# A change to a kernel

A Trainium2 kernel in raw Bass. Each change is traced through the code before it is run; then its result is given, and at the end why.

## The inputs

From the reference program:

~~~python
D_MODEL = 1024
BATCH = 1
SEQ = 1024
DEPTH = 1
DEC_BATCH = 1
DEC_SEQ = 64
PAST_LEN = 512
CHUNK = 64
HEAD_DIM = 64
WINDOW = 128
BAND_CHUNKS = WINDOW // CHUNK
N_HEADS_A = 8
N_KV_A = 2
GROUP_A = N_HEADS_A // N_KV_A
N_HEADS_B = 8
N_BUCKETS = 32
MAX_DISTANCE = 128
Q_BLOCK = 128
D_FF = 2816
PLE_DIM = 256
EPS = 1e-6
NEG = -1e30
A_WIDTH = N_HEADS_A * HEAD_DIM
B_WIDTH = N_HEADS_B * HEAD_DIM
IN_WIDTHS = (A_WIDTH, N_KV_A * HEAD_DIM, N_KV_A * HEAD_DIM, B_WIDTH, B_WIDTH, B_WIDTH, N_HEADS_B)
IN_WIDTH = sum(IN_WIDTHS)
kernel_name = 'chunk_streaming_swa_fox_hybrid_step'
~~~

The reference program's inputs, by name, type and shape:

~~~text
x_prompt: float32 [1, 1024, 1024]
x_sample: float32 [1, 64, 1024]
cache_a_k: float32 [1, 1, 128, 2, 64]
cache_a_v: float32 [1, 1, 128, 2, 64]
cache_b_k: float32 [1, 1, 512, 8, 64]
cache_b_v: float32 [1, 1, 512, 8, 64]
cache_b_logf: float32 [1, 1, 512, 8]
p_prompt: float32 [1, 1, 1024, 256]
p_sample: float32 [1, 1, 64, 256]
ffn1_norm: float32 [1, 1024]
ffn1_w_in: float32 [1, 1024, 5632]
ffn1_w_out: float32 [1, 2816, 1024]
mix_norm: float32 [1, 1024]
w_in: float32 [1, 1024, 2312]
b_forget: float32 [1, 8]
q_norm_a: float32 [1, 64]
k_norm_a: float32 [1, 64]
q_norm_b: float32 [1, 64]
k_norm_b: float32 [1, 64]
sink_a: float32 [1, 8]
rel_bias: float32 [32, 8]
w_branch_a: float32 [1, 512, 1024]
w_branch_b: float32 [1, 512, 1024]
w_branch_gate: float32 [1, 1024, 2048]
w_out: float32 [1, 1024, 1024]
ffn2_norm: float32 [1, 1024]
ffn2_w_in: float32 [1, 1024, 5632]
ffn2_w_out: float32 [1, 2816, 1024]
ple_norm: float32 [1, 1024]
w_ple_gate: float32 [1, 1024, 1024]
w_ple_proj: float32 [1, 256, 1024]
~~~

## The kernel

This version passes the check below. Parts that the changes do not touch are left out, as marked.

~~~python
from contextlib import ExitStack
import itertools
import math
import numpy as np
import concourse.bass as bass
from concourse import mybir
F32 = mybir.dt.float32
F32R = mybir.dt.float32r
ALU = mybir.AluOpType
ACT = mybir.ActivationFunctionType
AX = mybir.AxisListType
P = 128
D_MODEL, D_FF, PLE_DIM = 1024, 2816, 256
SEQ, DEC, PAST, WINDOW = 1024, 64, 512, 128
TOK = SEQ + DEC
# ... lines 16 to 20 left out
CH = [(0, 364), (364, 364), (728, 360)]
CW = 364
NCH = len(CH)
FF_GROUPS = D_FF // (2 * P)
PAIRS = 4
QB = SEQ // P
KEYS_S = PAST + DEC
REL = 3 * P
FROW = SEQ + KEYS_S
BANKS = 6
W_RING = 3
WARM_UP = 14
FINAL_SPLITS = {0: 1, 12: 2, 18: 3}
STAT_STEPS = {2: (0, 1), 3: (2,)}
U_FFN = FF_GROUPS * 6
E_GROUP = 4 * NCH + 8 * NCH
E_FFN = FF_GROUPS * E_GROUP
U_MIX = 3 + PAIRS + 3 * PAIRS
E_MIX = 2 * NCH
# ... lines 40 to 46 stand in the diff
H_FFN = FF_GROUPS * 2 * NCH
H_MERGE = KD * NCH
MIX_UNITS = [("ka", 0, 1), ("va", 0, 2), ("qa", 0, 3), ("f", 0, 0), ("qa", 1, 4), ("qa", 2, 5), ("kb", 0, 8),
# ... lines 50 to 55 stand in the diff
    items = []
    for t in range(PAIRS):
        for bs in ((0, 1), (2, 3), (4, 5), (6, 7), (QB,)):
            parts, values = [], []
            for i, b in enumerate(bs):
                at = 256 * i
                if b == QB:
                    keys = [("cache", 0, WINDOW, 0), ("new", SEQ, DEC, WINDOW)]
                    vals = [("cache", 0, P, 0), ("new", QB, DEC, P)]
                elif b == 0:
                    keys, vals = [("new", 0, P, 0)], [("new", 0, P, 0)]
                else:
                    keys = [("new", (b - 1) * P, 2 * P, at)]
                    vals = [("new", b - 1, P, at), ("new", b, P, at + P)]
                parts.append(dict(b=b, at=at, width=sum(k[2] for k in keys), keys=keys, bias0=P if b == 0 else 0,
                                  ocol=0 if b == QB else (b % 4) * P))
                values += [(i, v, n == 0, n == len(vals) - 1) for n, v in enumerate(vals)]
            items.append(dict(branch="a", pair=t, tile=t, rows=DEC if bs[0] == QB else P, parts=parts, values=values,
                              opens=bs[0] in (0, 4, QB), first=True, last=True, diagonal=False,
                              out={3: (0, 512), 7: (512, 512), QB: (SEQ, DEC)}.get(bs[-1])))
    for p in range(PAIRS):
        for b in (7, 6, 5, 4, 3, 2, 1, 0, QB):
            total = KEYS_S if b == QB else (b + 1) * P
            for k0 in range(0, total, 512):
# ... lines 80 to 85 left out
                part = dict(b=b, at=0, width=w, keys=[(src, col, w, 0)], f0=k0, ocol=0 if b == QB else (b % 4) * P)
                items.append(dict(branch="b", pair=p, tile=PAIRS + p, rows=DEC if b == QB else P, parts=[part],
# ... lines 88 to 91 left out
ITEMS = attention_items()
N_ITEMS, ITEMS_A, ITEMS_B = len(ITEMS), 5, 14
FIRST_B = PAIRS * ITEMS_A
DENSE = 2 * NCH
LAG = {"a": 1, "b": 2}
ITEM_AT = {DENSE + g: g for g in range(N_ITEMS)}
TURN_AT = {DENSE + g + LAG[it["branch"]]: g for g, it in enumerate(ITEMS)}
VALUE_AT = {slot + 1: g for slot, g in TURN_AT.items()}
N_SLOTS = DENSE + N_ITEMS + 4
EVACS = list(itertools.accumulate(it["out"] is not None for it in ITEMS))
ROUNDS = list(itertools.accumulate(it["last"] for it in ITEMS))
MASKS = list(itertools.accumulate(it["branch"] == "b" and it["diagonal"] for it in ITEMS))
N_EVACS = EVACS[-1]
def take_table():
    done, total = [], 0
    for slot in range(N_SLOTS):
        if slot < DENSE:
            goal = PRODUCTS * (slot + 1)
        elif slot < DENSE + FIRST_B:
            goal = PRODUCTS * DENSE + 6 * NCH * PRODUCTS * (slot - DENSE + 1) // FIRST_B
# ... lines 112 to 117 stand in the diff
N_CHUNKS = NCH * (len(MIX_UNITS) - 2)
assert TAKEN[-1] == N_CHUNKS * PRODUCTS
def slot_of(product):
    return next(slot for slot in range(N_SLOTS) if TAKEN[slot] > product)
CHUNK_END = [slot_of((x + 1) * PRODUCTS - 1) for x in range(N_CHUNKS)]
CHUNKS_AT = {slot: [x for x in range(N_CHUNKS) if CHUNK_END[x] == slot] for slot in range(N_SLOTS)}
UNIT_START = {n: slot_of(NCH * (n - 2) * PRODUCTS) for n in range(2, len(MIX_UNITS))}
UNIT_END = {n: CHUNK_END[NCH * (n - 2) + NCH - 1] for n in range(2, len(MIX_UNITS))}
def stat_table():
    uses, normed, slot = {}, [], -1
    def use(ready, what):
        nonlocal slot
        slot = max(ready, slot + 1)
# ... lines 131 to 137 left out
    for n, (kind, pair, _) in enumerate(MIX_UNITS):
        if n >= 2 and kind[0] in "qk":
            for c in range(NCH):
                sums(n, c, CHUNK_END[NCH * (n - 2) + c] + 1)
        if kind[0] == "v" and n >= 2 or n == 2:
            v = 1 if n == 2 else n
            for group in range(3):
                use(0 if n == 2 else UNIT_END[n] + 1, ("values", len(turned), v, group))
# ... lines 146 to 148 left out
NORM_OF = {nc: r for r, nc in enumerate(NORMED)}
# ... lines 150 to 152 left out
def norm_needed(g):
    it = ITEMS[g]
    need = 0
    for part in it["parts"]:
        q_end = min(part["b"] * P + it["rows"], TOK)
        k_end = max([col + width for src, col, width, _ in part["keys"] if src == "new"], default=0)
        for kind, end in (("q" + it["branch"], q_end), ("k" + it["branch"], k_end)):
            n = UNIT_OF[kind, 0 if kind == "ka" else it["pair"]]
            c = sum(end > c0 for c0, _ in CH) - 1
# ... lines 162 to 169 left out
for _g in range(N_ITEMS):
    assert SUMS_SLOT[norm_needed(_g) - 1] + 1 <= DENSE + _g, (_g, norm_needed(_g))
    _slot = {g: slot for slot, g in VALUE_AT.items()}[_g]
    assert not values_needed(_g) or VALUES_SLOT[values_needed(_g) - 1] + 1 <= _slot, _g
Q_SIDE = {n: pair % 2 for n, (kind, pair, _) in enumerate(MIX_UNITS) if kind[0] == "q"}
K_SIDE = {n: 0 if kind == "ka" else 1 - pair % 2 for n, (kind, pair, _) in enumerate(MIX_UNITS) if kind[0] == "k"}
V_SIDE = {n: 1 if kind == "va" else pair % 2 for n, (kind, pair, _) in enumerate(MIX_UNITS) if kind[0] == "v"}
for _n, _side in Q_SIDE.items():
    if _n > 2 and (MIX_UNITS[_n][0], MIX_UNITS[_n][1]) != ("qa", 1):
        _kind, _pair, _ = MIX_UNITS[_n]
        _before = DENSE + ITEMS_A * (_pair - 1) - 1 if _kind == "qa" else DENSE + FIRST_B - ITEMS_A * (2 - _pair) - 1 \
            if _pair < 2 else DENSE + FIRST_B + ITEMS_B * (_pair - 1) - 1
        assert CHUNK_END[NCH * (_n - 2)] >= _before, (_n, CHUNK_END[NCH * (_n - 2)], _before)
class At:
    def __init__(self, base, step=0, i=0):
        self.base, self.step, self.i = base, step, i
    def __add__(self, k):
        return At(self.base + k, self.step, self.i)
    def __sub__(self, k):
        return self + (-k)
    def times(self, k):
        return At(self.base * k, self.step * k, self.i)
    def over(self, k):
        assert self.step % k == 0
        return At(self.base // k, self.step // k, self.i)
    def mod(self, k):
        assert self.step % k == 0
        return self.base % k
    @property
    def v(self):
        return self.base + self.i * self.step if self.step else self.base
def build(nc, x_t, w_units, gains, head_gains, b_forget, sinks, rel_table, constants,
          cache_ak, cache_av, cache_bk, cache_bv, cache_logf, ple_t,
          y_out, ka_out, va_out, kb_out, vb_out, logf_out):
    with ExitStack() as ctx:
# ... lines 205 to 212 left out
        def tensor(name, shape, at=None, dt=F32):
            n = 4 * int(np.prod(shape[1:]))
# ... lines 215 to 229 left out
        pre, pre_next = tensor("pre", [P, TOK], pre_at)
        sig, _ = tensor("sig", [P, TOK], pre_next)
        up_at = place(4 * 4 * CW)
        up, nxt = tensor("up", [P, 2, CW], up_at)
        prod, _ = tensor("prod", [P, 2, CW], nxt)
# ... lines 235 to 248 left out
        f_pre, _ = tensor("f_pre", [8, TOK], o_tile[6])
# ... lines 250 to 268 left out
        sink, _ = tensor("sink", [P, PAIRS, 4])
        neg_sink, _ = tensor("neg_sink", [P, PAIRS, 4])
# ... lines 271 to 283 left out
        q0, nxt = tensor("q0", [P, TOK], hid_at)
        k0, nxt = tensor("k0", [P, TOK], nxt)
        k1, nxt = tensor("k1", [P, TOK], nxt)
# ... lines 287 to 293 left out
        v_t, nxt = tensor("v_t", [P, TOK], up_at)
        v_samp0, nxt = tensor("v_samp0", [DEC, P], nxt)
        assert nxt <= up_at + 4 * 4 * CW
        q_side, k_side = (q0, q1), (k0, k1)
# ... lines 298 to 301 left out
        x_saved_dram = nc.dram_tensor("x_saved", [KD, P, TOK], F32, kind="Internal").ap()
        f_dram = nc.dram_tensor("f_cumulative", [8, FROW], F32, kind="Internal").ap()
        rel_dram = nc.dram_tensor("rel_by_position", [8, REL], F32, kind="Internal").ap()
        rows_dram = nc.dram_tensor("rel_rows", [8, P, REL], F32, kind="Internal").ap()
# ... lines 306 to 315 left out
        psum_full = sem("psum_full")
        psum_free = sem("psum_free")
# ... lines 318 to 333 left out
        pr_free = sem("pr_free")
# ... lines 335 to 355 left out
        kv_out = sem("kv_out")
# ... lines 357 to 379 left out
        def load_unit(sp, u):
            if u.base >= W_RING:
                sp.wait_ge(w_used, (u - (W_RING - 1)).v)
                plain_wait(sp)
            slot, at = u.mod(W_RING), u.base
            if MIX["u"] <= at < MERGE["u"]:
                at = MIX["u"] + MIX_UNITS[at - MIX["u"]][2]
            src = w_units[bass.ds(u.v, 1), :, :] if u.step else w_units[at:at + 1, :, :]
            sp.dma_start(w_raw[:, slot, :], src.rearrange("a p n -> (a p) n")).then_inc(w_in[slot], 16)
        def landed(u):
            return ((u - u.mod(W_RING)).over(W_RING) + 1).times(16).v
        def split_hi(act, u, s):
            slot = u.mod(W_RING)
            act.wait_ge(w_in[slot], landed(u))
            act.activation(w_hi[:, slot, :], w_raw[:, slot, :], ACT.Copy).then_inc(w_hi_done, 1)
        def split_lo(dve, u, s):
            slot = u.mod(W_RING)
            dve.wait_ge(w_hi_done, (s + 1).v)
            dve.tensor_tensor(w_lo[:, slot, :], w_raw[:, slot, :], w_hi[:, slot, :].bitcast(F32),
                              ALU.subtract).then_inc(w_lo_done, 1)
# ... lines 400 to 410 left out
        def head_parts(it):
            return [(i, part, h, 2 * i + h) for i, part in enumerate(it["parts"]) for h in range(2)]
# ... lines 413 to 417 left out
        def _(pe):
            def three(out, w_cols, u, hi, lo, first, last, then=None):
                slot = u.mod(W_RING)
                for n, (w, m) in enumerate(((w_hi, hi), (w_hi, lo), (w_lo, hi))):
# ... lines 422 to 425 left out
            def free_bank(e):
                if e.base >= BANKS:
                    pe.wait_ge(psum_free, (e - (BANKS - 1)).v)
            def unit(u, s, e):
                pe.wait_ge(w_lo_done, (s + 1).v)
                then = w_used
                for c, (c0, n) in enumerate(CH):
                    free_bank(e + c)
                    for k in range(KD):
                        mm = three(psum[:, (e + c).mod(BANKS), 0:n], slice(k * P, (k + 1) * P), u,
                                   h_hi[:, k, c0:c0 + n], h_lo[:, k, c0:c0 + n], k == 0, k == KD - 1, then)
                        then = None
                    mm.then_inc(psum_full, 1)
            def unit_pair(u, s, e, norm):
                for k in range(KD):
# ... lines 441 to 445 left out
                    for j in range(2):
# ... lines 447 to 452 left out
                        for c, (c0, n) in enumerate(CH):
# ... lines 454 to 456 left out
                            mm = three(psum[:, ev.mod(BANKS), 0:n], slice(k * P, (k + 1) * P), u + j,
# ... lines 458 to 463 left out
            def unit_out(u, s, e, rows, h_count=None):
# ... lines 465 to 467 left out
                for m in range(4):
                    for c, (c0, n) in enumerate(CH):
# ... lines 470 to 473 left out
                        for k in range(2):
                            mm = three(psum[:, ev.mod(BANKS), 0:n], slice(k * 512 + m * P, k * 512 + (m + 1) * P),
# ... lines 476 to 481 left out
            def first_stats():
# ... lines 483 to 486 left out
                for c, (c0, n) in enumerate(CH):
# ... lines 488 to 492 left out
            def stats(norm, chunks):
# ... lines 494 to 497 left out
                for c in chunks:
                    c0, n = CH[c]
# ... lines 500 to 504 left out
            def group_hidden(g, c, norm=None):
                if norm is None:
                    unit(c["u"], c["s"], c["e"])
                    unit(c["u"] + 1, c["s"] + 1, c["e"] + NCH)
                else:
                    unit_pair(c["u"], c["s"], c["e"], norm)
                for n in (2, 3):
                    unit(c["u"] + n, c["s"] + n, c["e"] + n * NCH)
# ... lines 513 to 515 left out
            def ffn(stage, norm, h0):
                u, s, e = At(stage["u"]), At(stage["s"]), At(stage["e"])
                group_hidden(0, dict(u=u, s=s, e=e), norm)
                with pe.Fori(0, (FF_GROUPS - 1) // 2) as i:
                    u, s, e = At(stage["u"] + 4, 12, i), At(stage["s"] + 4, 12, i), At(stage["e"] + 12, 2 * E_GROUP, i)
                    q = At(h0, 12, i)
                    for par in range(2):
                        group_hidden(1, dict(u=u + 6 * par, s=s + 6 * par, e=e + E_GROUP * par))
# ... lines 524 to 526 left out
            def unit_products(q0, q1):
                for q in range(q0, q1):
                    x, j = divmod(q, PRODUCTS)
                    n, c = 2 + x // NCH, x % NCH
                    c0, width = CH[c]
                    k, way = divmod(j, 3)
                    u = At(MIX["u"] + n)
                    slot = u.mod(W_RING)
                    if c == j == 0:
                        pe.wait_ge(w_lo_done, MIX["s"] + n + 1)
                    if j == 0 and x >= 2:
                        pe.wait_ge(pr_free, x - 1)
                    elif j == 0:
                        pe.wait_ge(psum_free, MIX["e"] + x + 1)
                    mm = pe.matmul(psum[:, x % 2, 0:width], (w_hi, w_hi, w_lo)[way][:, slot, k * P:(k + 1) * P],
                                   (h_hi, h_lo, h_hi)[way][:, k, c0:c0 + width], start=j == 0, stop=j == PRODUCTS - 1)
                    if c == j == 0:
                        mm.then_inc(w_used, 1)
                    if j == PRODUCTS - 1:
                        mm.then_inc(pr_full, 1)
            def scores(g, need):
# ... lines 548 to 555 left out
                if g == 0:
                    pe.wait_ge(psum_free, MIX["e"] + 5)
# ... lines 558 to 564 left out
                for i, part in enumerate(it["parts"]):
                    for n, (src, col, width, at) in enumerate(part["keys"]):
# ... lines 567 to 573 left out
            def turns(g):
# ... lines 575 to 577 left out
                if g == 0:
                    pe.wait_ge(psum_free, MIX["e"] + 6)
# ... lines 580 to 582 left out
                for h in range(2):
                    for j, (_, (_, _, width, at), _, _) in enumerate(it["values"]):
# ... lines 585 to 591 left out
            def values_product(g, thirds):
# ... lines 593 to 602 left out
                for j, (i, (src, b, width, _), first, last) in enumerate(it["values"]):
# ... lines 604 to 613 left out
            def sums_bank_free(slot):
                before = max((k for k in ST_AT if k < slot), default=None)
                if before is None:
                    pe.wait_ge(psum_free, MIX["e"] + 3)
# ... lines 618 to 621 left out
            def head_sums(slot, r):
                n = CH[NORMED[r][1]][1]
# ... lines 624 to 627 left out
            def turned_values(slot, v, group):
                sums_bank_free(slot)
                if v == 1:
                    pe.wait_ge(psum_free, MIX["e"] + 6)
                else:
                    pe.wait_ge(pr_free, NCH * (v - 1))
                if group < 2:
                    for j in range(4):
                        b = 4 * group + j
                        mm = pe.transpose(psum[:, ST, j * P:(j + 1) * P], v_t[:, b * P:(b + 1) * P], ident)
                else:
                    mm = pe.matmul(psum[0:DEC, ST, 0:P], v_t[:, SEQ:TOK], ident, start=True, stop=True)
# ... lines 640 to 662 left out
                    if use and use[0] == "values":
                        turned_values(slot, use[2], use[3])
            pe.wait_ge(set_up, 1)
            for _ in range(WARM_UP):
                pe.matmul(psum[:, 7, 0:P], ones[:], ones[:], start=True, stop=True)
            ffn(FFN1, 0, 0)
            u, s, e = At(MIX["u"]), At(MIX["s"]), At(MIX["e"])
            unit_pair(u, s, e, 1)
            mix()
            pe.wait_ge(pr_free, N_CHUNKS)
            pe.wait_ge(head_sum_read, len(NORMED))
# ... lines 674 to 682 stand in the diff
                    for br in range(2):
                        ev = e + 6 + 2 * c + br
                        free_bank(ev)
                        for k in range(4):
                            mm = pe.matmul(psum[:, ev.mod(BANKS), 0:n],
                                           w_raw[:, slot, (4 * br + k) * P:(4 * br + k + 1) * P],
                                           o_t[:, 4 * br + k, c0:c0 + n], start=k == 0, stop=k == 3)
                            if then is not None:
                                mm.then_inc(then, 1)
                                then = None
                        mm.then_inc(psum_full, 1)
            for g in range(4):
# ... lines 695 to 701 stand in the diff
            ffn(FFN2, 2, H_FFN + H_MERGE)
            u, s, e = At(PLE["u"]), At(PLE["s"]), At(PLE["e"])
            for half in range(2):
                if half == 0:
                    unit_pair(u, s, e, 3)
                for m in range(2 if half == 0 else 0, 4):
                    unit(u + m, s + m, e + NCH * m)
                u, s, e = u + 4, s + 4, e + 4 * NCH
                if half == 0:
                    pe.wait_ge(ple_lo_done, 1)
                unit_out(u, s, e, hid[0])
                u, s, e = u + 1, s + 1, e + 4 * NCH
        @block.scalar
        def _(act):
            def hidden_hi(q, par, tile):
                for c, (c0, n) in enumerate(CH):
                    act.wait_ge(prod_done, (q + c + 1).v)
                    act.activation(hid[par][0][:, tile, c0:c0 + n], prod[:, (q + c).mod(2), 0:n],
                                   ACT.Copy).then_inc(hid_hi_done, 1)
            def scaled_hi(norm, m, c):
                c0, w = CH[c]
                act.activation(h_hi[:, m, c0:c0 + w], x[:, m, c0:c0 + w], ACT.Copy,
                               scale=gain[:, norm * KD + m:norm * KD + m + 1]).then_inc(h_hi_done, 1)
            def norm_hi(norm, n, ready):
                m, c = divmod(n, NCH)
                c0, w = CH[c]
# ... lines 728 to 732 left out
            def roots(norm):
                for c, (c0, n) in enumerate(CH):
# ... lines 735 to 737 left out
            def group_hidden(u, s, e, q, par, norm=None):
                for tile in range(2):
                    if norm is None or tile == 0:
                        k = 2 * tile + (1 if norm is None else 2)
                        split_hi(act, u + k, s + k)
                    if norm is not None and tile == 0:
                        roots(norm)
                    for c, (c0, n) in enumerate(CH):
                        act.wait_ge(psum_free, (e + 6 * tile + c + 1).v)
                        act.activation(sig[:, c0:c0 + n], pre[:, c0:c0 + n], ACT.Sigmoid).then_inc(sig_done, 1)
                    k = 4 if tile else 2 if norm is None else 3
                    split_hi(act, u + k, s + k)
                    hidden_hi(q + 3 * tile, par, tile)
            def ffn(stage, norm, h0, sg0):
                u, s, e, q = At(stage["u"]), At(stage["s"]), At(stage["e"]), At(h0)
                group_hidden(u, s, e, q, 0, norm)
                with act.Fori(0, (FF_GROUPS - 1) // 2) as i:
                    for par in range(2):
# ... lines 756 to 758 left out
                        split_hi(act, u + 5, s + 5)
                        split_hi(act, u + 6, s + 6)
                u, s, e = At(stage["u"] + U_FFN - 2), At(stage["s"] + U_FFN - 2), stage["e"] + E_FFN - 24
                for n in range(24):
                    if n in FINAL_SPLITS:
                        k = FINAL_SPLITS[n]
                        split_hi(act, u + k, s + k)
                    norm_hi(norm + 1, n, (psum_free, e + n + 1))
# ... lines 767 to 778 left out
            def values_by_token(z):
                v, group = TURNED[z]
                before = 0 if v == 1 else UNIT_OF["vb", 0] if v == UNIT_OF["vb", 0] else 1
                if before == 1:
                    act.wait_ge(pv_done, FIRST_B + ITEMS_B * (MIX_UNITS[v][1] - 1))
# ... lines 784 to 790 left out
            def head_square(r):
                n, c = NORMED[r]
                c0, width = CH[c]
                if n == 0:
                    act.wait_ge(psum_free, MIX["e"] + c + 1)
                else:
                    act.wait_ge(pr_free, NCH * (n - 2) + c + 1)
# ... lines 798 to 801 left out
            def head_root(r):
                width = CH[NORMED[r][1]][1]
# ... lines 804 to 836 left out
            def log_forget():
                act.wait_ge(f_step, 1)
                act.activation(f_abs[:], f_pre[:], ACT.Abs).then_inc(f_act, 1)
# ... lines 840 to 845 left out
            def mix():
                act.preload_act_table_set("natural_log_exp_and_others")
                for slot in range(N_SLOTS):
                    if slot - 1 in TURN_AT:
                        copies(TURN_AT[slot - 1])
                    late, use = ST_AT.get(slot - 1), ST_AT.get(slot)
                    if late and late[0] == "values":
                        values_by_token(late[1])
                    if use and use[0] == "sums":
                        head_square(use[1])
                    if slot in ITEM_AT and ITEMS[ITEM_AT[slot]]["last"]:
                        exponents(ITEM_AT[slot])
                    if use and use[0] == "sums":
# ... lines 859 to 865 stand in the diff
                        log_forget()
            act.dma_start(gain[:], gains).then_inc(gain_in, 16)
            act.dma_start(onehot[:], constants[0:N_BUCKETS, 3 * P:3 * P + REL]).then_inc(consts_in, 16)
            act.dma_start(table[:], rel_table).then_inc(consts_in, 16)
            act.dma_start(consts[:], constants[:, 0:3 * P]).then_inc(consts_in, 16)
            act.dma_start(head_gain[:], head_gains).then_inc(consts_in, 16)
            act.dma_start(b_f[:], b_forget).then_inc(consts_in, 16)
            split_hi(act, At(0), At(0))
            act.wait_ge(gain_in, 16)
            for m in range(KD):
                act.wait_ge(x_in[m], 16)
                act.activation(h_hi[:, m, :], x[:, m, :], ACT.Copy, scale=gain[:, m:m + 1]).then_inc(h_hi_done, NCH)
                if m == 0:
                    split_hi(act, At(1), At(1))
# ... lines 880 to 886 left out
                    act.dma_start(rel_dram, table_rel[:]).then_inc(table_out, 16)
            act.wait_ge(set_up, 2)
            act.activation(eps_root[:], eps[:], ACT.Sqrt)
            act.wait_ge(table_out, 16)
            ffn(FFN1, 0, 0, 0)
            u, s, e = At(MIX["u"]), At(MIX["s"]), At(MIX["e"])
            split_hi(act, u + 2, s + 2)
            roots(1)
            mix()
            def merge_group(g, last):
                u, s, e = At(MERGE["u"] + 8 * g), At(MERGE["s"] + 6 * g), At(MERGE["e"] + 48 * g)
# ... lines 898 to 907 stand in the diff
                if last:
                    for n in range(24):
                        if n in FINAL_SPLITS:
                            k = FINAL_SPLITS[n]
                            split_hi(act, u + 6 + k, s + 4 + k)
                        norm_hi(2, n, (psum_free, (e + 24 + n + 1).v))
                else:
                    split_hi(act, u + 7, s + 5)
                    split_hi(act, u + 8, s + 6)
            for g in range(4):
                merge_group(g, g == 3)
            ffn(FFN2, 2, H_FFN + H_MERGE, 0)
            u, s, e = At(PLE["u"]), At(PLE["s"]), At(PLE["e"])
            for half in range(2):
                for m in range(4):
                    if half == m == 0:
                        split_hi(act, u + 2, s + 2)
                        roots(3)
                    elif half or m >= 2:
                        split_hi(act, u + 1, s + 1)
                    for c, (c0, n) in enumerate(CH):
                        act.wait_ge(psum_free, (e + c + 1).v)
# ... lines 930 to 935 left out
                if half == 0:
                    split_hi(act, u + 1, s + 1)
                u, s, e = u + 1, s + 1, e + 4 * NCH
        @block.vector
        def _(dve):
            def scaled_lo(norm, m, c):
                c0, w = CH[c]
# ... lines 943 to 946 left out
            def norm_lo(norm, n):
                m, c = divmod(n, NCH)
                c0, w = CH[c]
                dve.wait_ge(h_hi_done, 24 * norm + n + 1)
                scaled_lo(norm, m, c)
            def inverse(norm, c):
                c0, n = CH[c]
                dve.wait_ge(root_done, NCH * norm + c + 1)
                dve.reciprocal(rstd[:, c0:c0 + n], root[:, c0:c0 + n]).then_inc(rstd_done, 1)
            def read_scaled(out, e, c, norm=None):
                c0, n = CH[c]
                if norm is not None:
                    dve.wait_ge(rstd_done, NCH * norm + c + 1)
                dve.wait_ge(psum_full, (e + 1).v)
                rows = out.shape[0]
                dve.tensor_tensor(out, psum[0:rows, e.mod(BANKS), 0:n], rstd[0:rows, c0:c0 + n],
                                  ALU.mult).then_inc(psum_free, 1)
            def hidden_lo(q, par, tile, c):
                c0, n = CH[c]
                dve.wait_ge(hid_hi_done, (q + c + 1).v)
                dve.tensor_tensor(hid[par][1][:, tile, c0:c0 + n], prod[:, (q + c).mod(2), 0:n],
                                  hid[par][0][:, tile, c0:c0 + n].bitcast(F32), ALU.subtract).then_inc(hid_lo_done, 1)
            def group_hidden(u, s, e, q, ga, par, norm=None):
                for tile in range(2):
                    et, qt = e + 6 * tile, q + 3 * tile
                    if norm is None or tile == 0:
                        k = 2 * tile + (1 if norm is None else 2)
                        split_lo(dve, u + k, s + k)
                    for c, (c0, n) in enumerate(CH):
                        if norm is not None and tile == 0:
                            inverse(norm, c)
                        read_scaled(pre[:, c0:c0 + n], et + c, c, norm if tile == 0 else None)
                    for c, (c0, n) in enumerate(CH):
                        dve.wait_ge(sig_done, (ga["sg"] + 3 * tile + c + 1).v)
                        dve.tensor_tensor(pre[:, c0:c0 + n], pre[:, c0:c0 + n], sig[:, c0:c0 + n],
                                          ALU.mult).then_inc(gated, 1)
                    k = 4 if tile else 2 if norm is None else 3
                    split_lo(dve, u + k, s + k)
                    for c, (c0, n) in enumerate(CH):
                        read_scaled(up[:, c % 2, 0:n], et + 3 + c, c)
                        dve.wait_ge(psum_free, (et + 3 + c + 1).v)
                        dve.wait_ge(gated, (ga["ga"] + 3 * tile + c + 1).v)
                        dve.tensor_tensor(prod[:, (qt + c).mod(2), 0:n], up[:, c % 2, 0:n], pre[:, c0:c0 + n],
                                          ALU.mult).then_inc(prod_done, 1)
                        if c:
                            hidden_lo(qt, par, tile, c - 1)
                    hidden_lo(qt, par, tile, NCH - 1)
            def add_out(e, m, c, half):
                c0, n = CH[c]
                dve.wait_ge(psum_full, (e + 1).v)
                dve.scalar_tensor_tensor(x[:, m, c0:c0 + n], psum[:, e.mod(BANKS), 0:n], half, x[:, m, c0:c0 + n],
                                         ALU.mult, ALU.add).then_inc(psum_free, 1)
            def final_out(u, s, e, norm, half):
                done = 0
                for n in range(24):
                    if n in FINAL_SPLITS:
                        k = FINAL_SPLITS[n]
                        split_lo(dve, u + k, s + k)
# ... lines 1005 to 1010 left out
            def ffn(stage, norm, h0, g0, sg0):
                u, s, e, q = At(stage["u"]), At(stage["s"]), At(stage["e"]), At(h0)
                group_hidden(u, s, e, q, dict(ga=At(g0), sg=At(sg0)), 0, norm)
                with dve.Fori(0, (FF_GROUPS - 1) // 2) as i:
                    for par in range(2):
                        u, s = At(stage["u"] + 4 + 6 * par, 12, i), At(stage["s"] + 4 + 6 * par, 12, i)
                        e = At(stage["e"] + 12 + E_GROUP * par, 2 * E_GROUP, i)
                        group_hidden(u, s, e, At(h0 + 6 + 6 * par, 12, i),
                                     dict(ga=At(g0 + 6 + 6 * par, 12, i), sg=At(sg0 + 6 + 6 * par, 12, i)), 1 - par)
                        for n in range(24):
                            if n % 12 == 0:
                                split_lo(dve, u + 5 + n // 12, s + 5 + n // 12)
                            add_out(e + 12 + n, n // NCH, n % NCH, 0.5)
                u, s, e = At(stage["u"] + U_FFN - 2), At(stage["s"] + U_FFN - 2), At(stage["e"] + E_FFN - 24)
# ... lines 1025 to 1031 stand in the diff
                kind, pair, _ = MIX_UNITS[n]
                c0, width = CH[c]
                rows = 8 if kind == "f" else P
# ... lines 1035 to 1040 stand in the diff
                    dve.wait_ge(x_saved, 16 * KD)
                dve.wait_ge(pr_full, x + 1)
                dve.tensor_tensor(unit_tile(n)[0:rows, c0:c0 + width], psum[0:rows, x % 2, 0:width],
                                  rstd[0:rows, c0:c0 + width], ALU.mult).then_inc(pr_free, 1)
            def head_norm(r):
                n, c = NORMED[r]
                c0, width = CH[c]
                kind = MIX_UNITS[n][0]
                dst = unit_tile(n)[:, c0:c0 + width]
                part, part_sq = y[:, r % 2, 0:width], y_sq[:, r % 2, 0:width]
                g = {"qa": 0, "ka": 1, "qb": 2, "kb": 3}[kind]
                dve.wait_ge(y_ready, 3 * r + 3)
# ... lines 1053 to 1096 left out
            def weights(g):
# ... lines 1098 to 1102 left out
                dve.wait_ge(exp_done, ROUNDS[g] + min(g + 1, FIRST_B))
# ... lines 1104 to 1116 left out
            def log_forget():
                dve.wait_ge(f_act, 3)
                dve.wait_ge(f_step, 2)
                dve.scalar_tensor_tensor(f_abs[:], f_pre[:], 0.0, f_abs[:], ALU.min, ALU.subtract).then_inc(f_step, 1)
# ... lines 1121 to 1132 left out
            def mix(e):
                for c, (c0, n) in enumerate(CH):
                    inverse(1, c)
                    read_scaled(k0[:, c0:c0 + n], e + c, c, 1)
                for c, (c0, n) in enumerate(CH):
                    read_scaled(v_t[:, c0:c0 + n], e + NCH + c, c)
                dve.memset(ones_row[:], 1.0)
                dve.wait_ge(sink_in, 32)
                dve.tensor_scalar(neg_sink[:], sink[:], -1.0, None, ALU.mult).then_inc(neg_sink_done, 1)
                for slot in range(N_SLOTS):
                    before = ST_AT.get(slot - 1)
                    if before and before[0] == "sums":
# ... lines 1145 to 1151 stand in the diff
                        weights(ITEM_AT[slot])
                    for x in CHUNKS_AT[slot]:
                        read_chunk(x)
                    if slot == DENSE - 1:
                        dve.wait_ge(pr_free, 2 * NCH)
                        dve.tensor_scalar(f_pre[:], f_pre[:], b_f[:, 0:1], None, ALU.add).then_inc(f_step, 2)
                    if slot == DENSE + 1:
                        log_forget()
            dve.memset(ones[:], 1.0).then_inc(set_up, 1)
            dve.memset(eps[:], EPS).then_inc(set_up, 1)
            split_lo(dve, At(0), At(0))
            for m in range(KD):
# ... lines 1164 to 1166 left out
                if m == 0:
                    split_lo(dve, At(1), At(1))
# ... lines 1169 to 1174 left out
                                      ALU.add).then_inc(sumsq_done, 2 if m == 1 else 1)
            dve.wait_ge(consts_in, 16 * 5)
            for g, scale in enumerate((HD ** -0.5, -1.0, HD ** -0.5, -1.0)):
                op = dve.tensor_scalar(head_gain[:, g:g + 1], head_gain[:, g:g + 1], scale / (2 * HD), None, ALU.mult)
            op.then_inc(set_up, 1)
            ffn(FFN1, 0, 0, 0, 0)
            u, s, e = At(MIX["u"]), At(MIX["s"]), At(MIX["e"])
            split_lo(dve, u + 2, s + 2)
            mix(e)
            def merge_group(g, last):
                u, s, e = At(MERGE["u"] + 8 * g), At(MERGE["s"] + 6 * g), At(MERGE["e"] + 48 * g)
# ... lines 1186 to 1199 stand in the diff
                            dve.wait_ge(sig_done, (sg + 6 * tile + 3 * br + c + 1).v)
                            dve.wait_ge(psum_full, (ev + 1).v)
# ... lines 1202 to 1208 stand in the diff
                    hidden_lo(qt, 0, tile, NCH - 1)
                if last:
                    final_out(u + 6, s + 4, e + 24, 2, 1.0)
                    return
                for n in range(24):
                    if n % 12 == 0:
                        split_lo(dve, u + 7 + n // 12, s + 5 + n // 12)
                    if n == 0 and g == 0:
                        dve.wait_ge(x_back, 16 * KD)
                    add_out(e + 24 + n, n // NCH, n % NCH, 1.0)
            for g in range(4):
# ... lines 1220 to 1223 left out
            for half in range(2):
                for m in range(4):
                    if half == m == 0:
                        split_lo(dve, u + 2, s + 2)
                    elif half or m >= 2:
                        split_lo(dve, u + 1, s + 1)
                    for c, (c0, n) in enumerate(CH):
                        if half == m == 0:
                            inverse(3, c)
                        read_scaled(ple_gate[:, m, c0:c0 + n], e + c, c, 3 if half == m == 0 else None)
# ... lines 1234 to 1238 left out
                if half == 0:
                    split_lo(dve, u + 1, s + 1)
                for m in range(4):
                    for c, (c0, n) in enumerate(CH):
# ... lines 1243 to 1245 left out
                        dve.tensor_tensor(gate, psum[:, e.mod(BANKS), 0:n], gate, ALU.mult).then_inc(psum_free, 1)
                        dve.wait_ge(psum_free, (e + 1).v)
# ... lines 1248 to 1252 left out
        def _(pool):
            def norm_sums(norm):
                for n in range(24):
                    m, c = divmod(n, NCH)
                    c0, w = CH[c]
# ... lines 1258 to 1266 left out
            for t in range(PAIRS):
# ... lines 1268 to 1274 left out
            for g, it in enumerate(ITEMS):
                if it["branch"] == "b" and it["diagonal"]:
# ... lines 1277 to 1286 left out
                    for h in range(2):
                        if MASKS[g] == 1 and h == 0:
                            pool.wait_ge(bias_ready, 2 * PAIRS)
# ... lines 1290 to 1295 left out
        def _(sp):
            def ffn(stage):
                for n in range(3, 6):
                    load_unit(sp, At(stage["u"] + n))
                with sp.Fori(0, (FF_GROUPS - 1) // 2) as i:
                    for n in range(12):
                        load_unit(sp, At(stage["u"] + 6 + n, 12, i))
            def load_x(m):
                sp.dma_start(x[:, m, :], x_t[m, :, :]).then_inc(x_in[m], 16)
            load_unit(sp, At(0))
            load_x(0)
            load_unit(sp, At(1))
            for m in range(1, KD):
                load_x(m)
            load_unit(sp, At(2))
# ... lines 1311 to 1315 left out
            u = At(MIX["u"])
# ... lines 1317 to 1328 left out
            load_unit(sp, u)
            load_unit(sp, u + 1)
            for m in range(KD):
                sp.wait_ge(psum_free, FFN1["e"] + E_FFN - 24 + NCH * (m + 1))
                sp.dma_start(x_saved_dram[m, :, :], x[:, m, :]).then_inc(x_saved, 16)
            load_unit(sp, u + 2)
            sp.wait_ge(psum_full, MIX["e"])
            sp.dma_start(f_cum[:, SEQ:SEQ + PAST], cache_logf).then_inc(cumlog_in, 16)
            for part in range(2):
                src = bass.AP(tensor=sinks.tensor, offset=sinks.offset, ap=[[0, P], [2, PAIRS], [1, 2]])
                sp.dma_start(sink[:, :, 2 * part:2 * part + 2], src).then_inc(sink_in, 16)
            sp.wait_ge(bias_saved, 16 * 8)
            load_bias(0)
            load_bias(1)
            sp.wait_ge(x_saved, 16 * KD)
            sp.wait_ge(h_lo_done, 48)
            sp.wait_ge(sumsq_done, sumsq_count(2))
            sp.dma_start(ak_t[:], cache_ak).then_inc(acache_in, 16)
            sp.dma_start(av_tok[:], cache_av).then_inc(acache_in, 16)
            load_unit(sp, u + 3)
            load_unit(sp, u + 4)
            load_keys(0)
            load_values(0)
            for slot in range(N_SLOTS):
                if slot == 0:
                    sp.wait_ge(psum_free, MERGE["e"])
                    sp.dma_start(va_out, v_t[:]).then_inc(kv_out, 16)
                if slot == SUMS_SLOT[2] + 1:
                    sp.wait_ge(normed, NCH)
                    sp.dma_start(ka_out, k0[:]).then_inc(kv_out, 16)
                if slot == DENSE + 2:
                    sp.wait_ge(f_step, 4)
                    sp.dma_start(logf_out, f_abs[:]).then_inc(f_out, 16)
                    sp.wait_ge(f_step, 7)
                    sp.dma_start(f_dram, f_cum[:]).then_inc(f_saved, 16)
                    sp.wait_ge(f_saved, 16)
                    sp.wait_ge(f_out, 16)
# ... lines 1366 to 1372 stand in the diff
                        sp.wait_ge(pr_free, NCH * (n - 1))
                        sp.dma_start(vb_out[p, :, :], v_t[:]).then_inc(kv_out, 16)
                    if kind == "kb" and SUMS_SLOT[NORM_OF[n, NCH - 1]] + 1 == slot:
                        sp.wait_ge(normed, NORM_OF[n, NCH - 1] + 1)
                        sp.dma_start(kb_out[p, :, :], k_side[K_SIDE[n]][:]).then_inc(kv_out, 16)
                g = ITEM_AT.get(slot)
                if g is not None and g < 2 * ITEMS_A and g % ITEMS_A == ITEMS_A - 1:
                    sp.wait_ge(score_read, 2 * g + 2)
                    load_bias(2 + g // ITEMS_A)
                if g is not None and g >= FIRST_B and (g - FIRST_B) // ITEMS_B < PAIRS - 1:
                    p, k = divmod(g - FIRST_B, ITEMS_B)
                    if k == ITEMS_B - 3:
                        sp.wait_ge(score_read, 2 * g + 2)
                        load_decay(p + 1, f_keys, 0, SEQ, fkeys_in)
                    if k == ITEMS_B - 1:
                        sp.wait_ge(score_read, 2 * g + 2)
                        load_decay(p + 1, f_samp, SEQ, KEYS_S, fsamp_in)
                        load_keys(p + 1)
                g = VALUE_AT.get(slot)
# ... lines 1392 to 1402 stand in the diff
            ffn(FFN2)
            u = At(PLE["u"])
            sp.dma_start(ple_raw[:], ple_t).then_inc(ple_in, 16)
            for n in range(10):
                load_unit(sp, u + n)
            for m in range(KD):
                sp.wait_ge(y_done, NCH * (m + 1))
                sp.dma_start(y_out[m, :, :], x[:, m, :]).then_inc(out_done, 16)
            sp.wait_ge(out_done, 16 * KD)
def buckets():
    rel = np.arange(-(2 * P - 1), P + 1)
# ... lines 1414 to 1439 left out
def weight_units(a):
# ... lines 1441 to 1446 left out
    units += [columns(fb, 0), columns(ka, 0), columns(va, 0)] + [columns(qa, t * P) for t in range(PAIRS)]
    for p in range(PAIRS):
# ... lines 1449 to 1461 left out
def kernel(**inputs):
# ... lines 1463 to 1469 left out
    arrays = {
# ... lines 1471 to 1480 left out
        "cache_bk": a["cache_b_k"][0, 0].reshape(PAST, PAIRS, P).transpose(1, 2, 0),
        "cache_bv": a["cache_b_v"][0, 0].reshape(PAST // P, P, PAIRS, P).transpose(2, 1, 0, 3).reshape(PAIRS, P, PAST),
# ... lines 1483 to 1485 left out
    outs = {"y_out": (KD, P, TOK), "ka_out": (P, TOK), "va_out": (P, TOK), "kb_out": (PAIRS, P, TOK),
            "vb_out": (PAIRS, P, TOK), "logf_out": (8, TOK)}
    nc = bacc.Bacc("TRN2", target_bir_lowering=False, num_devices=1)
    arrays = {k: np.ascontiguousarray(v) for k, v in arrays.items()}
    aps = {k: nc.dram_tensor(k, v.shape, mybir.dt.from_np(v.dtype), kind="ExternalInput").ap() for k, v in arrays.items()}
    aps.update({k: nc.dram_tensor(k, shape, F32, kind="ExternalOutput").ap() for k, shape in outs.items()})
# ... lines 1492 to 1502 left out
~~~

## The check

Each version is built for the chip and then run in the instruction-level simulator with its race detector on. The run must end, and the outputs must be finite and agree with the reference within bounds. A version can fail by a data race, a semaphore race, a deadlock, NaN or inf, wrong values, a read of memory that it has not written, or a refusal by the build. The simulator fills memory that was never written with NaN and refuses most reads of bytes that still belong to an earlier tile. The race detector takes semaphore waits and drains, with what follows from them, as order. Queue order serves between TensorE's matmuls and transposes, except in the row-tile case below; on another engine it does not order a compute instruction's write after an earlier compute instruction's read, whatever the distance. It also counts as data races, when nothing orders them, two engines on one PSUM bank and 32-partition quadrant, reads included; two matmuls from different row tiles of one tiling mode into one bank and quadrant; and two Pool instructions in which different Q7 cores both read or both write the same 16 partitions, the cores being counted from each operand's start partition. A wait on an engine's compute instruction covers its earlier compute instructions. Most reads of SBUF or PSUM bytes last written under another tensor's name are refused, padding included.

## Change 1, to the kernel above

~~~diff
--- before.py
+++ after.py
@@ -40,7 +40,7 @@
 U_MERGE, S_MERGE, E_MERGE = 8 * 4, 6 * 4, 4 * (2 * 4 * NCH + 8 * NCH)
 FFN1 = dict(u=0, s=0, e=0)
 MIX = dict(u=U_FFN, s=U_FFN, e=E_FFN)
-MERGE = dict(u=MIX["u"] + U_MIX, s=MIX["s"] + U_MIX, e=MIX["e"] + E_MIX)
+MERGE = dict(u=MIX["u"] + U_MIX, s=MIX["s"] + U_MIX, e=MIX["e"] + E_MIX - 2 * NCH)
 FFN2 = dict(u=MERGE["u"] + U_MERGE, s=MERGE["s"] + S_MERGE, e=MERGE["e"] + E_MERGE)
 PLE = dict(u=FFN2["u"] + U_FFN, s=FFN2["s"] + U_FFN, e=FFN2["e"] + E_FFN)
 N_UNITS = PLE["u"] + 10
@@ -50,6 +50,7 @@
              ("qa", 3, 6), ("qb", 0, 7), ("vb", 0, 9)]
 for _p in range(1, PAIRS):
     MIX_UNITS += [("qb", _p, 7 + 3 * _p), ("kb", _p, 8 + 3 * _p), ("vb", _p, 9 + 3 * _p)]
+MIX_UNITS += [("ga", 0, U_MIX), ("gb", 0, U_MIX + 1)]
 UNIT_OF = {(kind, pair): n for n, (kind, pair, _) in enumerate(MIX_UNITS)}
 PRODUCTS = 3 * KD
 def attention_items():
@@ -112,6 +113,8 @@
         else:
             per, n = 3 * NCH * PRODUCTS, min(slot - DENSE - FIRST_B + 1, 3 * ITEMS_B)
             goal = PRODUCTS * DENSE + 6 * NCH * PRODUCTS + per * n // ITEMS_B
+            gates = min(max(slot - DENSE - FIRST_B + 1 - 3 * ITEMS_B, 0), ITEMS_B)
+            goal += 2 * NCH * PRODUCTS * gates // ITEMS_B
         done.append(goal)
     return done
 TAKEN = take_table()
@@ -674,9 +677,10 @@
             pe.wait_ge(values_done, len(TURNED))
             pe.wait_ge(score_read, 2 * N_ITEMS)
             pe.wait_ge(turn_done, 2 * N_ITEMS)
-            def merge_tile(u, s, e):
-                unit(u, s, e)
-                unit(u + 1, s + 1, e + 3)
+            def merge_tile(u, s, e, gates=True):
+                if gates:
+                    unit(u, s, e)
+                    unit(u + 1, s + 1, e + 3)
                 then, slot = w_used, (u + 2).mod(W_RING)
                 pe.wait_ge(w_in[slot], landed(u + 2))
                 for c, (c0, n) in enumerate(CH):
@@ -695,7 +699,7 @@
                 u, s, e = At(MERGE["u"] + 8 * g), At(MERGE["s"] + 6 * g), At(MERGE["e"] + 48 * g)
                 if g == 0:
                     pe.wait_ge(o_done, N_EVACS)
-                merge_tile(u, s, e)
+                merge_tile(u, s, e, g > 0)
                 merge_tile(u + 3, s + 2, e + 12)
                 unit_out(u + 6, s + 4, e + 24, hid[0], At(H_FFN + 6 * g))
                 unit_out(u + 7, s + 5, e + 36, hid[0])
@@ -859,7 +863,7 @@
                         head_root(use[1])
                     if slot in VALUE_AT:
                         outputs(VALUE_AT[slot])
-                    for n in range(3, len(MIX_UNITS) + 1):
+                    for n in range(3, len(MIX_UNITS)):
                         if UNIT_START[n - 1] == slot:
                             split_hi(act, At(MIX["u"] + n), At(MIX["s"] + n))
                     if slot == DENSE:
@@ -898,10 +902,15 @@
                 q, sg = At(H_FFN + 6 * g), At(H_FFN + 12 * g)
                 for tile in range(2):
                     ut, st, et = u + 3 * tile, s + 2 * tile, e + 12 * tile
-                    split_hi(act, ut + 1, st + 1)
-                    for buf, eb in ((pre, et), (sig, et + 3)):
+                    early = g == tile == 0
+                    if not early:
+                        split_hi(act, ut + 1, st + 1)
+                    for j, buf in enumerate((q0, k1) if early else (pre, sig)):
                         for c, (c0, n) in enumerate(CH):
-                            act.wait_ge(psum_free, (eb + c + 1).v)
+                            if early:
+                                act.wait_ge(pr_free, N_CHUNKS)
+                            else:
+                                act.wait_ge(psum_free, (et + NCH * j + c + 1).v)
                             act.activation(buf[:, c0:c0 + n], buf[:, c0:c0 + n], ACT.Sigmoid).then_inc(sig_done, 1)
                     split_hi(act, ut + 3, st + 2)
                     hidden_hi(q + 3 * tile, 0, tile)
@@ -1025,7 +1034,7 @@
                 final_out(u, s, e, norm + 1, 0.5)
             def unit_tile(n):
                 kind = MIX_UNITS[n][0]
-                return v_t if kind[0] == "v" else f_pre if kind == "f" else \
+                return v_t if kind[0] == "v" else {"f": f_pre, "ga": q0, "gb": k1}[kind] if kind[0] in "fg" else \
                     q_side[Q_SIDE[n]] if n in Q_SIDE else k_side[K_SIDE[n]]
             def read_chunk(x):
                 n, c = 2 + x // NCH, x % NCH
@@ -1035,6 +1044,8 @@
                 if c == 0 and kind == "vb":
                     dve.wait_ge(values_full, 3 * (pair + 1))
                     dve.wait_ge(kv_out, 32 * (pair + 1))
+                if c == 0 and kind == "gb":
+                    dve.wait_ge(kv_out, 32 * PAIRS)
                 if c == 0 and kind == "kb" and pair:
                     dve.wait_ge(kv_out, 32 * pair)
                 if x == NCH + NCH - 1 or n == UNIT_OF["qa", 1]:
@@ -1145,7 +1156,7 @@
                         head_norm(before[1])
                     if slot in ITEM_AT:
                         scores(ITEM_AT[slot])
-                    for n in range(3, len(MIX_UNITS) + 1):
+                    for n in range(3, len(MIX_UNITS)):
                         if UNIT_START[n - 1] == slot - 1:
                             split_lo(dve, At(MIX["u"] + n), At(MIX["s"] + n))
                     if slot in ITEM_AT and ITEMS[ITEM_AT[slot]]["last"]:
@@ -1186,14 +1197,17 @@
                 q, sg = At(H_FFN + 6 * g), At(H_FFN + 12 * g)
                 for tile in range(2):
                     ut, st, et, qt = u + 3 * tile, s + 2 * tile, e + 12 * tile, q + 3 * tile
-                    split_lo(dve, ut + 1, st + 1)
-                    for c, (c0, n) in enumerate(CH):
-                        read_scaled(pre[:, c0:c0 + n], et + c, c)
-                    for c, (c0, n) in enumerate(CH):
-                        read_scaled(sig[:, c0:c0 + n], et + 3 + c, c)
+                    early = g == tile == 0
+                    gate_a, gate_b = (q0, k1) if early else (pre, sig)
+                    if not early:
+                        split_lo(dve, ut + 1, st + 1)
+                        for c, (c0, n) in enumerate(CH):
+                            read_scaled(pre[:, c0:c0 + n], et + c, c)
+                        for c, (c0, n) in enumerate(CH):
+                            read_scaled(sig[:, c0:c0 + n], et + 3 + c, c)
                     split_lo(dve, ut + 3, st + 2)
                     for c, (c0, n) in enumerate(CH):
-                        for br, buf in enumerate((pre, sig)):
+                        for br, buf in enumerate((gate_a, gate_b)):
                             ev = et + 6 + 2 * c + br
                             if g == tile == br == c == 0:
                                 dve.wait_ge(kv_out, 32 * (PAIRS + 1))
@@ -1202,7 +1216,7 @@
                             dve.tensor_tensor(buf[:, c0:c0 + n], psum[:, ev.mod(BANKS), 0:n], buf[:, c0:c0 + n],
                                               ALU.mult).then_inc(psum_free, 1)
                         dve.wait_ge(psum_free, (ev + 1).v)
-                        dve.tensor_tensor(prod[:, (qt + c).mod(2), 0:n], pre[:, c0:c0 + n], sig[:, c0:c0 + n],
+                        dve.tensor_tensor(prod[:, (qt + c).mod(2), 0:n], gate_a[:, c0:c0 + n], gate_b[:, c0:c0 + n],
                                           ALU.add).then_inc(prod_done, 1)
                         if c:
                             hidden_lo(qt, 0, tile, c - 1)
@@ -1366,7 +1380,7 @@
                     load_decay(0, f_keys, 0, SEQ, fkeys_in)
                     load_decay(0, f_samp, SEQ, KEYS_S, fsamp_in)
                 for n in range(2, len(MIX_UNITS)):
-                    if UNIT_END[n] == slot and n + 3 < len(MIX_UNITS) + 2:
+                    if UNIT_END[n] == slot:
                         load_unit(sp, u + n + 3)
                     kind, p, _ = MIX_UNITS[n]
                     if kind == "vb" and UNIT_END[n] == slot:
@@ -1392,11 +1406,10 @@
                 if g is not None and g >= FIRST_B and (g - FIRST_B) % ITEMS_B == ITEMS_B - 1 and g + 1 < N_ITEMS:
                     sp.wait_ge(pv_done, g + 1)
                     load_values((g - FIRST_B) // ITEMS_B + 1)
-            load_unit(sp, At(MERGE["u"] + 2))
             sp.wait_ge(turn_full, 2 * N_ITEMS)
             for m in range(KD):
                 sp.dma_start(x[:, m, :], x_saved_dram[m, :, :]).then_inc(x_back, 16)
-            for n in range(3, U_MERGE):
+            for n in range(5, U_MERGE):
                 load_unit(sp, At(MERGE["u"] + n))
             for n in range(3):
                 load_unit(sp, At(FFN2["u"] + n))
~~~

### Trace

1. Hunks in order.
- H1: `MERGE["e"]` becomes `MIX["e"]`, six lower; touches every `psum_full`/`psum_free` count based on MERGE, FFN2, PLE.
- H2: `MIX_UNITS` gains `ga`, `gb` at n = 19, 20; `N_CHUNKS` goes from 51 to 57.
- H3: `take_table` adds 2·3·24 products over the last 14 item slots.
- H4, H5: PE `merge_tile` skips its two `unit` calls for g = 0, tile 0.
- H6, H10: ACT `split_hi` and DVE `split_lo` in `mix` run over n = 3..20.
- H7: ACT early sigmoids act on `q0`, `k1` after `pr_free >= N_CHUNKS`.
- H8, H9: `unit_tile` maps `ga` to `q0`, `gb` to `k1`; a `kv_out >= 128` wait for `gb`.
- H11, H12: DVE merge uses `gate_a`, `gate_b` and drops one `split_lo` and six `read_scaled` for the early tile.
- H13, H14: SP loads unit n+3 for every n; merge loads start at 5.
- Untouched but dependent on H1: SP's `sp.wait_ge(psum_free, MERGE["e"])` at slot 0.

2. Constants. FF_GROUPS = 2816/256 = 11, U_FFN = 66, E_GROUP = 36, E_FFN = 396, U_MIX = 19. MIX e = 396. MERGE e was 402 and is now 396. The old `MIX_UNITS` holds 7 + 3 + 9 = 19 entries, equal to U_MIX.

3. Does the assert `TAKEN[-1] == N_CHUNKS * PRODUCTS` hold? With KD = 8, PRODUCTS = 24. DENSE gives 144, the A phase 432, the B phase 216·42/14 = 648, total 1224 = 51·24. The gates add 144, giving 1368 = 57·24. N_ITEMS = 20 + 56 = 76, N_SLOTS = 86; `gates` reaches 14 at slot 81. The assert holds. `ga` and `gb` start with "g", so `stat_table`, Q_SIDE, K_SIDE and V_SIDE ignore them.

4. PE event numbering. `unit_pair(u, s, e, 1)` makes events 396..401, so `psum_full` ends at 402. Early `merge_tile` uses `ev = e + 6 + 2c + br` = 402..407, banks 0..5, continuing the count. `free_bank(402)` waits `psum_free >= 397`, long met; banks 0 and 1 were last read by `read_chunk`, covered by `pe.wait_ge(pr_free, N_CHUNKS)` = 57. Tile 1 starts at e + 12 = 408. The group still spans 48 counts from 396, and FFN2 e follows as 396 + 192. The numbering is continuous.

5. Weight ring. `load_unit` remaps only for `at < MERGE["u"]` = 85; units 85 and 86 load directly, which equals MIX u + 19 and + 20, the indices listed. SP loads u..u+4 before the loop, then n+3 for n = 2..20, that is 5..23, which is MERGE + 4. The tail starts at 5. Every unit loads once. The load of MIX+23 at UNIT_END[20] waits `w_used >= MIX u + 21` = 87, reached when unit 21 starts. That `w_used` increment on the first product of unit n+1 follows the last product of unit n in PE order, so slot reuse is ordered. MIX+22 (MERGE+3) at UNIT_END[19] waits `w_used >= 86`... precisely (66 + 22 − 2) = 86, met at unit 20's start, and its slot (88 mod 3 = 1) is that of unit 85 = MIX+19. That start follows the last product of unit 19 in PE order, so PE has finished reading that slot. Closed.

6. Splits. ACT splits n = 3..20 in `mix`, s counts 69..86. In the early tile `split_hi(ut + 1)` is skipped, since 86 is done; `split_hi(ut + 3, st + 2)` is unit 88 with s = 87, the next count. It writes `w_hi` slot 1, last read by unit 85's matmuls; `pr_free >= 57` before the sigmoids covers them. DVE mirrors this. Counts of `w_hi_done` and `w_lo_done` stay in step.

7. `q0` overwrite by `ga`. Q_SIDE 0 was last held by `qb` pair 2; pair 2's scores end at slot 6 + 20 + 42 − 1 = 67. `ga` chunk 0 (x = 51) needs TAKEN > 1247: at slot 70, 144·3/14 = 30 gives 1254. DVE's `scores` of item 61 ran at slot 67; its lines are left out, so whether they wait on the PE score is not shown.

8. `k1` overwrite by `gb`. K_SIDE is 1 − pair % 2, so `k1` belongs to pairs 0 and 2. The `kb_out[2]` store reads it. Stores on `kv_out`: va, ka, then kb0, vb0, kb1, vb1, kb2, vb2 make eight, 128. kb3 and vb3 are issued by about slot 68, while `gb` chunk 0 ends near slot 77. So `kv_out >= 128` is a wait that later DMAs could help fill; the Trainium skill, "DMA: Bandwidth & Descriptors", warns that DMAs in flight on one semaphore fill each other's count. Against this, `vb` pair 3 waited the same 128 earlier on DVE. At that point kb3's store needs `normed` from DVE's `head_norm`, which may precede the vb3 chunk 0 read, so even that cover is not clear from the printed lines. This is a possible later fault.

9. The slot 0 store of `v_t`. SP runs `sp.wait_ge(psum_free, MERGE["e"])` then `sp.dma_start(va_out, v_t[:])`. DVE `mix(e)` writes `k0` for events 396..398 and `v_t` for events 399..401, each `read_scaled` incrementing `psum_free`; the last `v_t` write brings it to 402. The old wait of 402 covered exactly that. The new value is 396, met at the end of FFN1's `final_out`, before any `v_t` write.

10. Does another SP wait cover those writes? Before the loop: `psum_free` up to 396, `psum_full >= 396`, `bias_saved`, `x_saved`, `h_lo_done >= 48`, `sumsq_done`: none follows the `v_t` reads. `load_unit(u + 3)` waits `w_used >= 67` and `load_unit(u + 4)` waits `w_used >= 68`. Units 66 and 67 are the pair in `unit_pair`; the count 67 comes from a PE matmul of that pair, and the count 68 from unit 68's first product in `unit_products`. The lines of `unit_pair` placing its increments are left out; of DVE's reads in `mix`, unit 68's first product waits only for `psum_free >= 397`, the first `k0` read, and DVE writes `v_t` chunks only after that. The last DVE write (event 401) follows the pair's last matmul, so nothing in the pair can follow it. The count 69 comes from unit 69 in `unit_products`, and SP waits for it only at UNIT_END[2], after the store. `plain_wait`, `load_keys` and `load_values` are left out; for pair 0 they load cache data. No printed line orders the DMA read of `v_t` after DVE's write.

11. Form of the failure. `v_t` is placed at `up_at`, over `up` and `prod`. With `w_used >= 68` met at unit 68's first product, SP likely issues the store before DVE has written `v_t`, so the DMA may read bytes last written as `up` or `prod`, which the simulator refuses. If intervening loads delay SP past the DVE writes, or the DMA read is performed after them, the detector reports an unordered write and read. The increments `then = w_used` sit on the first matmul of a unit in `unit`, and unit 68's sits on its first product; after it SP only issues a few DMAs, while DVE may still have two `k0` reads before its first `v_t` write. The read then meets bytes under the names `up` and `prod`.

12. Weighing. The lost order at slot 0 of SP is certain on every schedule and comes before the `kv_out` and `q0` questions of steps 7 and 8. The root is a missing wait between DVE's `v_t` writes and the `va_out` store. By the timing of step 11 the store is expected to read the region before `v_t` is written, while it still holds `up` and `prod`, so the forecast is a refused read of another tile's data, with a reported data race as the alternative.

Verdict before the run: it reads memory that it has not written, or goes out of bounds (chance of passing: 4 in 100).

### Result

The version failed with a data race.

~~~text
RaceCondition: Single-core race (core 0)
WRITE(v_t_111) without proper synchronization with prior op READ(v_t_111) that updates kv_out to 16, but this WRITE only waited on kv_out >= 0. The prior op is SDMA packets on HWDGE queue of SP (qSPDynamicHW) engines 0,1,2,3,4,5,6,7,8,9,10,11,12,13,14,15 (#104 on engine 0).
Prior Instruction I-15664 :  SP DMACopy wait:S[psum_free]>=396 out=[dt.float32@va_out_set:[[1088, 128], [1, 1088]]] in=[dt.float32@v_t_111_set:[[1088, 128], [1, 1088]]] queue=qSPDynamicHW mode=Copy oob_is_err=True cce_op=AluOpType.bypass single_packet=False ant_dge_precooked=True  update:S[kv_out]+=16
Current Instruction I-12296 : DVE TensorTensor wait:S[psum_full]>=400 out=[dt.float32@v_t_111_set:[[1088, 128], [1, 364]]] in=[dt.float32@psum_set+1536:[[4096, 128], [1, 364]], dt.float32@rstd_81_set:[[1088, 128], [1, 364]]] op=AluOpType.mult  update:S[psum_free]++1
~~~

## Trying a fix

Step 9 found it. In the message, SP instruction I-15664 waits `psum_free` for only 396 and reads `v_t`, which DVE's I-12296 writes. The store needs count 402, so the wait takes its base from MIX, `MIX["e"] + E_MIX`, leaving the merge numbering alone.

~~~diff
--- before.py
+++ after.py
@@ -1366,5 +1366,5 @@
             for slot in range(N_SLOTS):
                 if slot == 0:
-                    sp.wait_ge(psum_free, MERGE["e"])
+                    sp.wait_ge(psum_free, MIX["e"] + E_MIX)
                     sp.dma_start(va_out, v_t[:]).then_inc(kv_out, 16)
                 if slot == SUMS_SLOT[2] + 1:
~~~

Count 402 follows all three writes of `v_t`, so the store reads finished data. The `kv_out` wait of `gb` looks safe: by the slot counts kb3's store follows DVE's wait for 128 at vb3, and vb3's store follows it too. By slot order PE's last reads of `q0` and `k1` precede the gate chunks. The remaining risk is the likely overlay of `hid` on `q0` and `k1`, which needs chunk bytes to line up. Chance of passing: 84 in 100.

The patched version passed the check.

The pass confirms that count 402 puts the `va_out` store behind DVE's writes of `v_t`; the patched version was not run on a chip. The patch cures the fault and gives up nothing of the change, since the kernel before it waited for 402 too. The forecast's overlay of `hid` on `q0` and `k1` is an inference from `hid_at`, where the printed code places `q0`; the lines that place `hid` are left out. No hunk was tested alone.

## Why change 1 failed

By the rule stated in the check, semaphore waits and drains, with what follows from them, count as order; none stood between this DMA read and DVE's writes. Before the change `MERGE["e"]` was also the end of the MIX events, and so the untouched SP wait covered the last `read_scaled` into `v_t`. A chip would be harmed too (not run): by the code, the store can copy leftover `up` and `prod` bytes into `va_out`.

The trace in hindsight. Steps 9 and 10 found the cause. Step 11 went wrong on the form of the failure, at "which the simulator refuses"; the run does not refute that the read met bytes last written as `up` and `prod`. Its timing matched the message, since the DMA came first. It assumed without checking that the refusal for another tensor's name would be raised before the race report. The run raised the race; why no refusal came first is not printed. Step 10 had shown the unordered pair on every schedule, while step 11 rested on a timing estimate, so step 12 should have ranked the race first.

Step 8 said the cover "is not clear from the printed lines". It likely closes. `TAKEN` ends kb3's last chunk at slot 63 (1162 > 1151) and vb3's first chunk at slot 64 (1177 > 1175). The sums of that kb3 chunk start at 64 or later, so its `head_norm` runs at 65 or later. DVE's wait for 128 therefore precedes kb3's store. The patched version keeps the `kv_out >= 128` wait and passed.

To carry over. When a change shifts a stage's base count such as `MERGE["e"]`, recompute every use of that name, including untouched waits that use it to mean the end of the previous stage. Where such a wait no longer covers an engine's writes before a DMA store, and nothing else orders them, the unordered pair holds on every schedule and ranks above a timing-dependent stale read.
